# A change to a kernel

A Trainium2 kernel in raw Bass. Each change is traced through the code before it is run; then its result is given, and at the end why.

## The inputs

From the reference program:

~~~python
D_MODEL = 1024
BATCH = 1
SEQ = 256
DEPTH = 1
CTX_LEN = 256
GRID_W = 64
D_MIX = D_MODEL
HEAD_DIM = 64
D_POOL = D_MIX // 4
D_RWKV = (D_MIX - D_POOL) // 2
D_HGRN = D_MIX - D_POOL - D_RWKV
POOL_WINDOWS = (2, 4, 8, 16)
N_POOL_GROUPS = len(POOL_WINDOWS)
POOL_GROUP = D_POOL // N_POOL_GROUPS
H_RWKV = D_RWKV // HEAD_DIM
H_HGRN = D_HGRN // HEAD_DIM
LORA_W = 64
LORA_A = 64
N_DIR = 2
HGRN_CHUNK = 32
D_RWKV_IN = 3 * D_RWKV + N_DIR * (LORA_W + LORA_A)
D_IN = D_POOL + D_RWKV_IN + 2 * D_HGRN + N_DIR * D_HGRN + D_MIX
ALPHA = float((2 * DEPTH) ** 0.25)
BETA = float((8 * DEPTH) ** -0.25)
LN_EPS = 1e-5
GN_EPS = 64e-5
RMS_EPS = 1e-6
DEPTH_2 = 2
SB_HEADS = 8
FOX_HEADS = 8
DSA_HEADS = 8
DSA_KV_HEADS = 2
DSA_GROUP = DSA_HEADS // DSA_KV_HEADS
IDX_HEADS = 4
IDX_DIM = 64
BRANCH_WIDTH = SB_HEADS * HEAD_DIM
N_BRANCH = 3
D_FF = 4 * D_MODEL
ROPE_THETA = 500000.0
ROT_DIM = HEAD_DIM // 4
Q_BLOCK = 128
TOPK_MAX = 256
NORM_EPS = 1e-6
COL_TOTAL = sum(COL_SIZES)
def setup_inputs(seed=0):
    out = dict(first_inputs(seed))
    for name, value in second_inputs(seed + 1).items():
        if name != "x":
            out[name + "_2"] = value
    return out
def setup_inputs(seed=0):
    import zlib
    import numpy as np
    out = dict(_drawn_inputs(seed))
    spreads = {}
    factors = {'rwkv_a0': 4.52,
     'rwkv_gn_g': 3.821,
     'rwkv_gn_b': 5.895,
     'hgrn_norm_g': 3.7,
     'g_final_2': 7.443,
     'pool_scale': 3.165}
    for name, (base, spread) in spreads.items():
        noise = np.random.default_rng([zlib.crc32(name.encode()), seed]).standard_normal(out[name].shape)
        drawn = base * np.exp(spread * noise) if base else spread * noise
        out[name] = jnp.asarray(drawn.astype(out[name].dtype))
    for name, factor in factors.items():
        out[name] = (out[name] * factor).astype(out[name].dtype)
    return out
~~~

## The kernel

This version passes the check below. Parts that the changes do not touch are left out, as marked.

~~~python
import collections
from contextlib import ExitStack
import numpy as np
import concourse.bass as bass
from concourse import mybir
F32 = mybir.dt.float32
I32 = mybir.dt.int32
ALU = mybir.AluOpType
ACT = mybir.ActivationFunctionType
AX = mybir.AxisListType.X
P = 128
D = 1024
KT = D // P
T = 256
HALF = 64
MODC = 3 * D
N_RW = 384
JT = N_RW // P
# ... lines 19 to 29 left out
SLOTS = 3
NB = 8
CONST = {}
FIRST_CONST = 3 * P
def constants():
# ... lines 35 to 53 left out
    for g, win in enumerate((2, 4, 8, 16)):
        left, right = win // 2, win - 1 - win // 2
        row, x = np.arange(P) // 64, np.arange(P) % 64
        lo, hi = np.maximum(x - left, 0), np.minimum(x + right, 63)
# ... lines 58 to 75 left out
STACK_A = [("mod_b", 24), ("rwkv_w0", 6), ("rwkv_a0", 6), ("rwkv_k_k", 3), ("rwkv_k_a", 3), ("rwkv_r_k", 6),
           ("rwkv_gn_g", 3), ("rwkv_gn_b", 3), ("hgrn_lb_logits", 6), ("hgrn_norm_g", 3), ("pool_scale", 2),
           ("ln_g", 8), ("ln_b", 8), ("rwkv_shift", 33)]
STACK_B = [("g_mix_2", 16), ("g_mlp_2", 16), ("g_final_2", 8)]
ROWS_A = sum(n for _, n in STACK_A)
ROWS_B = sum(n for _, n in STACK_B)
COL = {}
for _n, (_name, _rows) in enumerate(STACK_A + STACK_B):
# ... lines 84 to 93 stand in the diff
            [(0, 0, 512)], [(0, 512, 512)], [(0, 1024, 512)],
            [(0, 1536, 512)], [(0, 2048, 512)], [(0, 2560, 512)]] + [[(0, 4172 + 512 * n, 512)] for n in range(6)]
N_IN = len(LAYER_IN)
# ... lines 97 to 106 stand in the diff
        self.filled = sem(name + "_filled")
        self.emptied = {"A": sem(name + "_emptied_act"), "D": sem(name + "_emptied_dve")}
        self.at = {g: k for k, (g, _) in enumerate(plan) if g}
        self.n_filled = sum(1 for g, _ in plan if g)
        self.n_emptied = {e: sum(1 for g, x in plan if g and x == e) for e in "AD"}
        assert not loops or len(plan) % banks == 0
    def bank(self, g):
        return self.first + self.at[g] % self.banks
    def _full(self, g):
        return sum(1 for x, _ in self.plan[:self.at[g] + 1] if x)
    def _empty(self, g):
        e = self.plan[self.at[g]][1]
        return e, sum(1 for x, y in self.plan[:self.at[g] + 1] if x and y == e)
    def start(self, eng, which):
        if self.loops:
            sem, n = (self.filled, self.n_filled) if which == "P" else (self.emptied[which], self.n_emptied[which])
            eng.sem_inc(sem, n)
    def wait_filled(self, eng, g, it=0, before=0):
        n = self._full(g) + (0 if before or not self.loops else self.n_filled)
        eng.wait_ge(self.filled, it * self.n_filled + n)
    def wait_emptied(self, eng, g, it=0, before=0):
        e, n = self._empty(g)
        n += 0 if before or not self.loops else self.n_emptied[e]
        eng.wait_ge(self.emptied[e], it * self.n_emptied[e] + n)
    def wait_free(self, pe, g, it=0):
        k, before = self.at[g] - self.banks, 0
        while k < 0 or not self.plan[k][0]:
            if k < 0:
                if not self.loops or before:
                    return
                k, before = k + len(self.plan), 1
            else:
                k -= self.banks
        self.wait_emptied(pe, self.plan[k][0], it, before)
    def wait_all(self, eng):
        for e in "AD":
            if self.n_emptied[e]:
                eng.wait_ge(self.emptied[e], self.n_emptied[e] * (self.loops + 1 if self.loops else 1))
class Pool:
    def __init__(self, sem, name, plan, first, banks):
        self.filled = sem(name + "_filled")
        self.emptied = {"A": sem(name + "_emptied_act"), "D": sem(name + "_emptied_dve")}
        self.first, self.at, self.fill, self.empty, self.before = first, {}, {}, {}, {}
        at, held, met = 0, [None] * banks, {"A": 0, "D": 0}
        for g, e, n in plan:
            at = (at + at % n) % banks
            met[e] += 1
            self.at[g], self.fill[g], self.empty[g] = at, len(self.fill) + 1, (e, met[e])
            self.before[g] = [h for h in held[at:at + n] if h]
            held[at:at + n] = [g] * n
            at = (at + n) % banks
        self.met = met
    def bank(self, g):
        return self.first + self.at[g]
    def wait_filled(self, eng, g):
        eng.wait_ge(self.filled, self.fill[g])
    def wait_emptied(self, eng, g):
        e, n = self.empty[g]
        eng.wait_ge(self.emptied[e], n)
    def wait_free(self, pe, g):
        for e in "AD":
            last = [self.empty[h][1] for h in self.before[g] if self.empty[h][0] == e]
            if last:
                pe.wait_ge(self.emptied[e], max(last))
    def wait_all(self, eng):
# ... lines 172 to 188 stand in the diff
        steps.append((x, met[x] // n, met[x] % n))
# ... lines 190 to 193 left out
def run_streams(**streams):
    for x, _, _ in order_of_streams():
        next(streams[x])
# ... lines 197 to 205 stand in the diff
    "I": [x for l in range(1, 7) for x in ([(f"i{l}{d}", "A", 1) for d in range(2)],
                                           [(f"{y}{l}{d}", "D", 1) for d in range(2) for y in ("xt" if l < 6 else "x")])],
# ... lines 208 to 216 left out
def pool_of(x, j, k):
# ... lines 218 to 221 left out
    return {"T": "tail", "E": "prepare", "Y": "prepare", "N": "hgrn", "Q": "hgrn", "H": "hgrn", "M": "out"}.get(x, "rwkv")
def plan_of(pool):
# ... lines 224 to 233 stand in the diff
def plan_layer():
    p = [("ss1", "A", 1), ("qc0", "A", 1), ("qc1", "A", 1), ("kc", "A", 1), ("qi", "A", 1), ("vc", "A", 1), ("ki", "A", 1), ("wi", "D", 1),
# ... lines 236 to 253 left out
    def wait_filled(self, eng, g, l):
        Pool.wait_filled(self, eng, (g, l))
    def wait_emptied(self, eng, g, l):
        Pool.wait_emptied(self, eng, (g, l))
    def wait_free(self, pe, g, l):
        Pool.wait_free(self, pe, (g, l))
    def bank(self, g, l):
        return Pool.bank(self, (g, l))
# ... lines 262 to 266 left out
def build(nc, a, out, first=True, second=True, dump=None):
    ctx = ExitStack()
    with ctx:
        sems = {}
        def sem(name):
            if name not in sems:
                sems[name] = ctx.enter_context(nc.semaphore(name))
            return sems[name]
        arena = ctx.enter_context(nc.sbuf_tensor("arena", [P, 207 * 256], F32))
        top = [0]
        def take(n, shape=None):
            v = arena[:, top[0]:top[0] + n]
            top[0] += n
            assert top[0] <= 207 * 256, top[0]
            if shape:
                names = "abcd"[:len(shape)]
                v = v.rearrange("p (" + " ".join(names) + ") -> p " + " ".join(names),
                                **{x: s for x, s in zip(names, shape)})
            return v
        psum = ctx.enter_context(nc.psum_tensor("psum", [P, NB, 512], F32))
        ring = take(SLOTS * KT * 512, (SLOTS, KT, 512))
        const = take(N_CONST)
        cols = take(ROWS_A + ROWS_B)
        xr = take(KT * T, (KT, T))
        cos, sin = take(T), take(T)
# ... lines 292 to 298 left out
        def cst(name):
            o, n, of_layers = CONST[name]
            return (const2 if of_layers else const)[:, o:o + n]
# ... lines 302 to 305 left out
        us = take(11 * 512, (11, 512))
# ... lines 307 to 315 left out
        modc = take(48, (24, 2))
        silu_c = take(16, (KT, 2))
# ... lines 318 to 321 left out
        pos_i = take(T).bitcast(I32)
        dmid, nmid, ecol = take(8, (2, 4)), take(8, (2, 4)), take(16, (2, 2, 4))
        share = top[0]
        hq = take(JT * T, (JT, T))
        hi = take(JT * 512, (JT, 512))
        hz = take(6 * 512, (6, 512))
# ... lines 328 to 335 left out
        se = take(2 * T, (2, T))
# ... lines 337 to 346 left out
        cross = iback.rearrange("p (h d t) -> p h d t", h=2, d=2)
# ... lines 348 to 355 stand in the diff
        assert top[0] <= late
# ... lines 357 to 363 stand in the diff
        top[0] = late
        xt = take(KT * 512, (KT, 512))
        pv = take(2 * T, (2, T))
        pooled = take(2 * T, (2, T))
        top[0] = base
        ht = take(KT * T, (KT, T))
        gt = take(24 * T, (24, T))
# ... lines 371 to 400 left out
        assert KT * T + 32 * T <= (2 * KT + 36) * T
        raw = arena[:, raw0:raw0 + KT * T].rearrange("p (k t) -> p k t", t=T)
        gfb = arena[:, raw0 + 4 * T:raw0 + 8 * T]
        fin = arena[:, base + KT * T:base + KT * T + 2 * D].rearrange("p (m n) -> p m n", m=2)
        setup = Banks(sem, "setup", PLAN_SETUP)
        tl = Pool(sem, "tail", plan_of("tail"), 0, 4)
        rw = Pool(sem, "rwkv", plan_of("rwkv"), 0, 4)
        ep = Pool(sem, "prepare", plan_of("prepare"), 4, 2)
        hg = Pool(sem, "hgrn", plan_of("hgrn"), 6, 2)
        wo = Pool(sem, "mixed_out", [(f"wo{n}", "D", 1) for n in range(4)], 4, 4)
        rd = Banks(sem, "read", PLAN_READ)
        ly = LayerPool(sem, "layer", [((g, l), e, n) for l in range(LAYERS) for g, e, n in plan_layer()], 0, NB)
        en = Banks(sem, "end", PLAN_END)
        s_slot = [sem(f"slot{s}_landed") for s in range(SLOTS)]
        s_used = sem("chunks_used")
        s_const = sem("constants_landed")
        s_tables = sem("tables_landed")
        s_in = sem("inputs_landed")
        s_out = sem("out_landed")
        def bank(b, g, l=None):
            return psum[:, b.bank(g) if l is None else b.bank(g, l), :]
        def two(b, g, n0=0, n1=512, rows=slice(0, P), l=None):
# ... lines 423 to 434 left out
        def ht_flat(k):
            return ht[:, k, :]
# ... lines 437 to 443 stand in the diff
            return dict(xr=xr, ht=ht)
        N_SMALL = len(STACK_A) + len(STACK_B) + 6
        block = ctx.enter_context(nc.Block())
# ... lines 447 to 473 stand in the diff
                else:
                    before, end = divmod(l * LAYER_CHUNKS + i - SLOTS, LAYER_CHUNKS)
                    if CHUNK_ENDS[end]:
                        ly.wait_filled(sp, CHUNK_ENDS[end], before)
                    else:
                        sp.wait_ge(sem("down_read"), 6 * before + (end - 28 - (end > 31)) + 1)
                for dst, src in pieces:
                    sp.dma_start(dst, src).then_inc(s_slot[n % SLOTS], 16)
# ... lines 482 to 562 left out
        def prepare_tensor(pe, j, take_bank, turn):
            for x, w, src in (("w", wup, us[:, 9, :]), ("a", aup, us[:, 10, :])):
                if x == "w" and j == 0:
                    pe.wait_ge(sem("tanh_ready"), 1)
# ... lines 567 to 570 left out
                    yield
# ... lines 572 to 578 stand in the diff
            for d in range(2):
                mm = pe.matmul(b[:, 0:T], cst("blocks"), bt[:, d, :], start=d == 0, stop=d == 1)
# ... lines 581 to 583 left out
        def score_tensor(pe, j, take_bank, turn):
# ... lines 585 to 596 left out
            if j == 0:
                tl.wait_all(pe)
# ... lines 599 to 1014 left out
        def _(pe):
            ident, ones, blocks = cst("ident"), cst("ones"), cst("blocks")
            def used():
                pe.drain().then_inc(s_used, 1)
            def take_bank(b, g, it=None):
                if it is None:
                    b.wait_free(pe, g)
                else:
                    b.wait_free(pe, g, it)
                return bank(b, g, it)
            def turn(dst, src):
                n = src.shape[0]
                return pe.transpose(dst, src, ident[0:n, 0:n])
            def parameter_columns():
                pe.wait_ge(s_in, 16 * N_SMALL)
                for g, st, n in (("colsA", stackA, ROWS_A), ("colsB", stackB, ROWS_B)):
                    turn(take_bank(setup, g)[:, 0:n], st[0:n, :]).then_inc(setup.filled, 1)
            def raw_latent():
                pe.wait_ge(sem("x_landed"), 32)
                for g in range(4):
                    b = take_bank(setup, f"xr{g}")
                    for k in range(2):
                        for m in range(2):
                            o = k * T + m * P
                            mm = turn(b[:, o:o + P], x4[:, 2 + m, (2 * g + k) * P:(2 * g + k + 1) * P])
                    mm.then_inc(setup.filled, 1)
            pe.wait_ge(s_const, 16)
            pe.wait_ge(sem("c_landed"), 32)
# ... lines 1043 to 1088 stand in the diff
                        for t in range(2):
                            for k in range(KT):
# ... lines 1091 to 1097 stand in the diff
                            mm = pe.matmul(b[:, 0:T], xt[:, k, T + m * P:T + (m + 1) * P], w[:, k, 0:T], start=k == 0, stop=k == KT - 1)
# ... lines 1099 to 1110 stand in the diff
                        for gg in range(2):
                            g = 2 * n + gg
                            for m in range(2):
                                mm = pe.matmul(b[gg * HALF:(gg + 1) * HALF, m * P:(m + 1) * P], pv[:, m, g * HALF:(g + 1) * HALF],
# ... lines 1115 to 1122 stand in the diff
                        tl.wait_emptied(pe, f"pool{n}_0")
                        for gg in range(2):
# ... lines 1125 to 1130 stand in the diff
                    yield
                run_streams(T=tail_tensor(), E=turns_of(prepare_tensor, pe, take_bank, turn), S=turns_of(score_tensor, pe, take_bank, turn),
                            L=turns_of(full_tensor, pe, take_bank, turn), I=turns_of(inverse_tensor, pe, take_bank, turn),
                            C=turns_of(chain_tensor, pe, take_bank, turn), Y=turns_of(read_tensor, pe, take_bank, turn),
                            H=turns_of(hgrn_tensor, pe, take_bank, turn), Q=turns_of(hgrn_out_tensor, pe, take_bank, turn),
# ... lines 1136 to 1142 stand in the diff
                                       skip_group_check=True)
# ... lines 1144 to 1158 left out
            else:
                pe.sem_inc(s_used, len(FIRST))
                pe.wait_ge(setup.emptied["D"], 1)
                pe.sem_inc(setup.filled, 4)
# ... lines 1163 to 1260 left out
        def prepare_scalar(act, j, copy, done, emptied):
# ... lines 1262 to 1288 left out
            act.drain()
# ... lines 1290 to 1293 left out
            for d in range(2):
                act.wait_ge(sem("e_cumulated"), 2 * j + d + 1)
                for c in range(4):
                    q = slice(c * P, (c + 1) * P)
                    act.activation(sw[:, d, q], sw[:, d, q], ACT.Exp, scale=-DECAY, bias=dmid[:, d, c:c + 1])
                    if c >= 2:
# ... lines 1300 to 1305 stand in the diff
                done("e_decays")
# ... lines 1307 to 1309 left out
        def score_scalar(act, j, copy, done, emptied):
            if j == 0:
                act.wait_ge(sem("zeroed"), 1)
            def tokens(g, dst):
# ... lines 1314 to 1412 left out
        def _(act):
            def copy(dst, src, scale=1.0):
                return act.activation(dst, src, ACT.Copy, scale=scale)
            def done(name):
                act.drain().then_inc(sem(name), 1)
            def emptied(b, ins):
# ... lines 1419 to 1432 stand in the diff
                done("silu_ready")
# ... lines 1434 to 1445 stand in the diff
                        ins = act.activation(xt[:, k, s * T:(s + 1) * T], b[:, s * T:(s + 1) * T], ACT.Identity,
                                             bias=modc[:, k, 1 - s:2 - s], scale=modc[:, KT + k, 1 - s:2 - s])
                    emptied(setup, ins)
# ... lines 1449 to 1489 stand in the diff
                            Y=turns_of(read_scalar, act, copy, done, emptied), H=turns_of(hgrn_scalar, act, copy, done, emptied),
                            Q=turns_of(hgrn_out_scalar, act, copy, done, emptied), N=turns_of(rwkv_out_scalar, act, copy, done, emptied),
                            M=nothing(len(GROUPS["M"])))
                act.activation(rstd_ln[:, 0:1], one_, ACT.Ln)
                for k in range(KT):
                    act.wait_ge(sem("centred"), k + 1)
                    act.activation(sq[:, k, :], xr[:, k, :], ACT.Square).then_inc(sem("ln_squared"), 1)
                rd.wait_filled(act, "lnvar")
                emptied(rd, act.activation(rstd_ln, bank(rd, "lnvar")[:, 0:T], ACT.Ln, bias=eps(LN_EPS), scale=1.0 / D))
                act.drain()
# ... lines 1500 to 1516 left out
        def gained(dve, gain, ready, ks):
            for k in ks:
                dve.tensor_scalar(raw[:, k, :], xr[:, k, :], gain[:, k:k + 1], None, ALU.mult).then_inc(sem(ready), 1)
        def normed(dve, fence, ready):
            dve.reciprocal(rsq, rsq)
# ... lines 1522 to 1535 stand in the diff
            dve.wait_ge(sem("lb_exp"), 1)
# ... lines 1537 to 1541 left out
            fence()
# ... lines 1543 to 1549 stand in the diff
                if t < JT:
# ... lines 1551 to 1560 left out
            for d in range(2):
                o = COL["rwkv_r_k"] + JT * d
                dve.tensor_copy(rc[:, :, 3 + d:4 + d], cols[:, o:o + JT].unsqueeze(2))
            fence()
# ... lines 1565 to 1579 stand in the diff
                        S=turns_of(score_vector, dve, done, emptied, bc, fence), L=turns_of(full_vector, dve, done, emptied, bc, fence),
                        I=turns_of(inverse_vector, dve, done, emptied, bc, fence), C=turns_of(chain_vector, dve, done, emptied, bc, fence),
                        Y=turns_of(read_vector, dve, done, emptied, bc, fence), H=turns_of(hgrn_vector, dve, done, emptied, bc, fence),
# ... lines 1583 to 1585 left out
            for n in range(4):
                wo.wait_filled(dve, f"wo{n}")
                for t in range(2):
                    k = 2 * n + t
                    ins = dve.scalar_tensor_tensor(xr[:, k, :], bank(wo, f"wo{n}")[:, t * T:(t + 1) * T], modc[:, 2 * KT + k, 0:1],
                                                   xr[:, k, :], ALU.mult, ALU.add)
                    ins.then_inc(sem("summed"), 1)
            rd.wait_filled(dve, "lnsum")
            fence()
            for k in range(KT):
                dve.scalar_tensor_tensor(xr[:, k, :], bank(rd, "lnsum")[:, 0:T], -1.0 / D, xr[:, k, :], ALU.mult, ALU.add).then_inc(
                    sem("centred"), 1)
            fence()
            dve.sem_inc(rd.emptied["D"], 1)
            dve.wait_ge(sem("ln_scaled"), 1)
            gain = cols[:, COL["g_mix_2"]:COL["g_mix_2"] + KT]
# ... lines 1602 to 1606 left out
        def prepare_vector(dve, j, done, emptied, bc, fence):
# ... lines 1608 to 1640 left out
            done("e_bonus")
# ... lines 1642 to 1647 stand in the diff
                dve.scalar_tensor_tensor(la[:, d, :], la[:, d, :], -1.0, cl[:, d, :], ALU.mult, ALU.mult)
# ... lines 1649 to 1967 left out
        def _(dve):
            def done(name):
                dve.drain().then_inc(sem(name), 1)
            def emptied(b, ins):
                ins.then_inc(b.emptied["D"], 1)
# ... lines 1973 to 1982 left out
            setup.wait_filled(dve, "colsC")
            emptied(setup, dve.tensor_copy(ccol, bank(setup, "colsC")[:, 0:16].rearrange("p (s k) -> p s k", s=2)))
            done("c_columns")
            dve.wait_ge(sem("x_landed"), 32)
# ... lines 1987 to 1993 left out
            for g in range(4):
                setup.wait_filled(dve, f"xr{g}")
                emptied(setup, dve.tensor_copy(xr[:, 2 * g:2 * g + 2, :], bank(setup, f"xr{g}").rearrange("p (a t) -> p a t", a=2)))
            if first:
                dve.wait_ge(sem("std_ready"), 1)
                dve.reciprocal(rstd4, rstd4)
                fence()
# ... lines 2001 to 2029 stand in the diff
            emptied(setup, dve.tensor_copy(cols[:, ROWS_A:], bank(setup, "colsB")[:, 0:ROWS_B]))
# ... lines 2031 to 2033 left out
            else:
                dve.sem_inc(sem("residual_ready"), KT)
# ... lines 2036 to 2071 left out
~~~

## The check

Each version is built for the chip and then run in the instruction-level simulator with its race detector on. The run must end, and the outputs must be finite and agree with the reference within bounds. A version can fail by a data race, a semaphore race, a deadlock, NaN or inf, wrong values, a read of memory that it has not written, or a refusal by the build. The simulator fills memory that was never written with NaN and refuses most reads of bytes that still belong to an earlier tile.

## Change 1, to the kernel above

~~~diff
--- before.py
+++ after.py
@@ -84,10 +84,11 @@
     COL[_name] = sum(n for _, n in (STACK_A + STACK_B)[:_n])
 def rows_of(w, k0, k1, c0, c1):
     return w[k0 * P:k1 * P, c0:c1].rearrange("(k p) n -> p k n", p=P)
-FIRST = ([("mod_w", 512 * n, 512 * n + 512) for n in range(6)]
-         + [("w_in", a, b) for a, b in ((256, 768), (768, 1280), (1280, 1664), (1664, 2176), (2176, 2688),
-                                        (2688, 3200), (0, 256), (3200, 3712), (3712, 4224))]
-         + [("w_out", 0, 512), ("w_out", 512, 1024)])
+FIRST = [("mod_w", 0, 512, 0), ("mod_w", 512, 1024, 1), ("mod_w", 1024, 1536, 2), ("mod_w", 1536, 2048, 0),
+         ("w_in", 256, 768, 1), ("w_in", 768, 1280, 2), ("w_in", 1280, 1664, 0),
+         ("w_in", 1664, 2176, 2), ("w_in", 2176, 2688, 0), ("w_in", 2688, 3200, 2),
+         ("w_in", 0, 256, 0), ("mod_w", 2048, 2560, 2), ("mod_w", 2560, 3072, 0), ("w_in", 3200, 3712, 2), ("w_in", 3712, 4224, 0),
+         ("w_out", 0, 512, 1), ("w_out", 512, 1024, 0)]
 LAYER_IN = [[(0, 3080, 512)],
             [(0, 3592, 64), (64, 3592, 64), (128, 3656, 64), (192, 3656, 64), (256, 3848, 256)],
             [(0, 3720, 128), (128, 4104, 64), (192, 4104, 64), (256, 4168, 4), (260, 3072, 8), (324, 3072, 8)],
@@ -97,10 +98,12 @@
 LAYER_CHUNKS = N_IN + 3 + 2 + 8 + 8
 assert LAYER_CHUNKS % SLOTS == 0
 PIECES = [1] * len(FIRST) + [len(x) for x in LAYER_IN] + [1] * (LAYER_CHUNKS - N_IN)
+SLOT = [x[3] for x in FIRST] + [n % SLOTS for n in range(len(FIRST), len(FIRST) + LAYER_CHUNKS)]
 def landed(n):
-    return 16 * sum(PIECES[m] for m in range(n % SLOTS, n + 1, SLOTS))
+    return 16 * sum(PIECES[m] for m in range(n + 1) if SLOT[m] == SLOT[n])
 SLOT_PER_LAYER = [16 * sum(PIECES[len(FIRST) + i] for i in range(LAYER_CHUNKS) if (len(FIRST) + i) % SLOTS == s)
                   for s in range(SLOTS)]
+USERS_BEFORE = [max([m for m in range(n) if SLOT[m] == SLOT[n]], default=-1) + 1 for n in range(len(FIRST) + SLOTS)]
 class Banks:
     def __init__(self, sem, name, plan, loops=0, first=0, banks=NB):
         self.plan, self.loops, self.first, self.banks = plan, loops, first, banks
@@ -172,17 +175,17 @@
         for e in "AD":
             if self.met[e]:
                 eng.wait_ge(self.emptied[e], self.met[e])
-TAIL = "TETETEETEEHEHTEHEHTHETH"
+TAIL = "TTETETTTTTTTTETETEETEEHTETEHTHTHTETHTEH"
 def order_of_streams():
     turns, steps = list(TAIL), []
     for j in range(JT):
         more = j + 1 < JT
-        turns += list("SSS" + "ILHIHILHIHILHIHL")
+        turns += list("SSS" + "ILHILHILHILH")
         if more:
             n = "N" if j else ""
-            turns += list(f"IEQ{n}IEQ{n}IEQ{n}IEIEQ{n}EQ{n}IEQ{n}" + "CECHCHECHCHECHCHC" + "Y")
+            turns += list("IEHIEH" + f"IEQ{n}IEQ{n}IQ{n}IEQ{n}IEQ{n}IQ{n}" + "CECEHCEHCEHCHCHECHCE" + "Y")
         else:
-            turns += list("IQNIQNIQNIQNQNIQNIM" + "CMCMCMCMCMCMCMCM" + "YMNNMNMNNMMMMN")
+            turns += list("IHIH" + "IQNIQNIQNIQNIQNIQNM" + "CMCMCMCMCMCMCMCM" + "YMNNMNMNNMMMMN")
     met = collections.Counter()
     for x in turns:
         n = len(GROUPS[x])
@@ -197,9 +200,10 @@
     for x in streams.values():
         assert next(x, None) is None
 GROUPS = {
-    "T": [[("pv0", "D", 1), ("pv1", "D", 1)], [("g0", "A", 1)], [("g1", "A", 1)], [("pool0", "A", 1), ("pool1", "A", 1)],
-          [("g2", "A", 1)], [("pmix0", "D", 1), ("pmix1", "D", 1)], [("g3", "A", 1)]],
-    "E": [[("w0", "A", 1), ("w1", "A", 1)], [("a0", "A", 1), ("a1", "A", 1), ("kk", "A", 1)], [], [], [], [], [], [], [("bonus", "D", 1)], []],
+    "T": [[(f"fh{t}", "A", 1)] for t in range(12)]
+         + [[("pv0", "D", 1), ("pv1", "D", 1)], [("gt0", "D", 1)], [("pool0", "A", 1), ("pool1", "A", 1)], [("gt1", "D", 1)],
+            [("g0", "A", 1)], [("g1", "A", 1)], [("pmix0", "D", 1), ("pmix1", "D", 1)], [("g2", "A", 1)], [("g3", "A", 1)]],
+    "E": [[("w0", "A", 1), ("w1", "A", 1)], [("a0", "A", 1), ("a1", "A", 1), ("kk", "A", 1)], [], [], [], [], [], [], [], [], [("bonus", "D", 1)], []],
     "S": [[("vtok", "A", 1)] + [(f"{x}{d}", "A", 1) for d in range(2) for x in ("ktok", "btok")],
           [(f"{x}{d}", e, 2) for d in range(2) for x, e in (("up", "D"), ("low", "A"))], [(f"t0{d}", "A", 1) for d in range(2)]],
     "L": [[(f"lk{d}", "D", 2)] for d in range(2)] + [[(f"akb{d}", "D", 2)] for d in range(2)],
@@ -224,10 +228,9 @@
     return [(f"{g}_{j}", e, n) for x, j, k in order_of_streams() for g, e, n in GROUPS[x][k] if pool_of(x, j, k) == pool]
 def padded(plan, banks=NB):
     return plan + [(None, None)] * (-len(plan) % banks)
-PLAN_SETUP = ([("colsC", "D")] + [(f"mod{n}", "A") for n in range(4)] + [(f"xr{g}", "D") for g in range(4)]
-              + [(f"mod{n}", "A") for n in range(4, 6)]
-              + [("colsA", "D"), ("colsB", "D"), ("modT", "D")] + [(f"xt{k}", "A") for k in range(KT)]
-              + [(f"u{t}", "D") for t in range(11)] + [(f"fh{t}", "A") for t in range(12)])
+XT = [(f"xt{k}", "AD"[k % 2]) for k in range(KT)]
+PLAN_SETUP = ([("colsC", "D"), ("mod0", "A"), ("mod1", "A")] + [(f"xr{g}", "D") for g in range(4)] + [("mod2", "A")] + XT[:4]
+              + [("mod3", "A"), ("colsA", "D"), ("colsB", "D"), ("modT", "D")] + XT[4:] + [(f"u{t}", "D") for t in range(11)])
 PLAN_READ = [("lnsum", "D"), ("lnvar", "A")]
 PAIRS = [(x, p) for x in "BAC" for p in range(HEADS // 2)]
 FOX_ROWS = 72
@@ -348,8 +351,8 @@
         ktok, hstate = take(4 * P, (2, 2, P)), take(2 * P, (2, P))
         end_first = top[0]
         slots = [ring[:, n].rearrange("p k n -> p (k n)") for n in range(SLOTS)]
-        sw, la, cl, km = [slots[0][:, n * 1024:(n + 1) * 1024].rearrange("p (d t) -> p d t", d=2) for n in range(4)]
-        nd, n6, xh, xth = [slots[1][:, n * 1024:(n + 1) * 1024].rearrange("p (d u t) -> p d u t", d=2, t=HALF) for n in range(4)]
+        sw, la, cl, km = [slots[1][:, n * 1024:(n + 1) * 1024].rearrange("p (d t) -> p d t", d=2) for n in range(4)]
+        nd, n6, xh, xth = [slots[0][:, n * 1024:(n + 1) * 1024].rearrange("p (d u t) -> p d u t", d=2, t=HALF) for n in range(4)]
         xf, lkm = [slots[2][:, n * 2048:(n + 1) * 2048].rearrange("p (d u t) -> p d u t", d=2, t=P) for n in range(2)]
         top[0] = safe
         rstd_ln = take(T)
@@ -357,7 +360,7 @@
         top[0] = share
         x4 = take(4 * D, (4, D))
         stackA, stackB, stackC = take(P), take(P), take(P)
-        mrow = take(MODC)
+        mrow = take(2 * D)
         stats = take(4 * 12, (4, 2, 6))
         mv = take(8, (4, 2))
         assert top[0] <= late
@@ -437,7 +440,7 @@
         def seqs(ap):
             return ap.rearrange("p (s t) -> p s t", t=T)
         def use_chunk(pe, n, l=0):
-            s = n % SLOTS
+            s = SLOT[n]
             pe.wait_ge(s_slot[s], l * SLOT_PER_LAYER[s] + landed(n))
             return ring[:, s]
         def vars_of():
@@ -447,27 +450,28 @@
         @block.sync
         def _(sp):
             sp.dma_start(const[:, 0:FIRST_CONST], a["const"][:, 0:FIRST_CONST]).then_inc(s_const, 16)
-            for n, (w, c0, c1) in enumerate(FIRST):
-                if not first:
-                    sp.sem_inc(s_slot[n % SLOTS], 16)
-                    if n == 1:
-                        sp.dma_start(const[:, FIRST_CONST:], a["const"][:, FIRST_CONST:]).then_inc(s_tables, 16)
-                    continue
-                if n >= SLOTS:
-                    sp.wait_ge(s_used, n - SLOTS + 1)
+            for n, (w, c0, c1, s) in enumerate(FIRST):
+                if USERS_BEFORE[n]:
+                    sp.wait_ge(s_used, USERS_BEFORE[n])
+                if n == 2:
+                    for i, name in enumerate(("ctx", "x")):
+                        sp.dma_start(x4[:, 2 * i:2 * i + 2, :], a[name][0].rearrange("(m p) d -> p m d", p=P)).then_inc(sem("x_landed"), 16)
+                if n == 6:
+                    sp.dma_start(const[:, FIRST_CONST:], a["const"][:, FIRST_CONST:]).then_inc(s_tables, 16)
                 if n == 15:
                     ep.wait_filled(sp, f"btok1_{JT - 1}")
                     rw.wait_filled(sp, f"akb1_{JT - 1}")
                 if n == 16:
                     rw.wait_emptied(sp, f"x61_{JT - 1}")
-                sp.dma_start(ring[:, n % SLOTS, :, 0:c1 - c0], rows_of(a[w][0], 0, KT, c0, c1)).then_inc(
-                    s_slot[n % SLOTS], 16)
-                if n == 1:
-                    sp.dma_start(const[:, FIRST_CONST:], a["const"][:, FIRST_CONST:]).then_inc(s_tables, 16)
+                k0 = 0
+                if n == 0:
+                    k0 = KT // 2
+                    sp.dma_start(ring[:, s, 0:k0, 0:c1 - c0], rows_of(a[w][0], 0, k0, c0, c1)).then_inc(sem("first_half_landed"), 16)
+                sp.dma_start(ring[:, s, k0:KT, 0:c1 - c0], rows_of(a[w][0], k0, KT, c0, c1)).then_inc(s_slot[s], 16)
             def chunk(l, i, pieces):
                 n = len(FIRST) + i
                 if l == 0 and i < SLOTS:
-                    sp.wait_ge(s_used, n - SLOTS + 1)
+                    sp.wait_ge(s_used, USERS_BEFORE[n])
                     if i == 0:
                         rw.wait_emptied(sp, f"u31_{JT - 1}")
                         rw.wait_filled(sp, f"y_{JT - 1}")
@@ -572,7 +576,7 @@
             pe.wait_ge(sem("e_squared"), j + 1)
             pe.matmul(take_bank(ep, f"kk_{j}"), cst("blocks"), rn, start=True, stop=True).then_inc(ep.filled, 1)
             yield
-            for _ in range(6):
+            for _ in range(8):
                 yield
             pe.wait_ge(sem("e_bonus"), j + 1)
             b = take_bank(ep, f"bonus_{j}")
@@ -1043,46 +1047,49 @@
             turn(take_bank(setup, "colsC")[:, 0:16], stackC[0:16, :]).then_inc(setup.filled, 1)
             if first:
                 pe.wait_ge(sem("silu_ready"), 1)
-                for n in range(6):
-                    if n == 4:
-                        raw_latent()
-                    w = use_chunk(pe, n)
+                def modulation(n):
+                    w = ring[:, SLOT[n]]
                     b = take_bank(setup, f"mod{n}")
                     for k in range(KT):
+                        if n == 0 and k == 0:
+                            pe.wait_ge(sem("first_half_landed"), 16)
+                        elif k == (0 if n else KT // 2):
+                            use_chunk(pe, n)
                         mm = pe.matmul(b[0:2, :], silu_c[:, k, :], w[:, k, :], start=k == 0, stop=k == KT - 1)
                     mm.then_inc(setup.filled, 1)
                     used()
+                def normalised(ks):
+                    for k in ks:
+                        b = take_bank(setup, f"xt{k}")
+                        for m in range(4):
+                            mm = turn(b[:, m * P:(m + 1) * P], x4[:, m, k * P:(k + 1) * P])
+                        mm.then_inc(setup.filled, 1)
+                modulation(0)
+                modulation(1)
+                raw_latent()
+                modulation(2)
+                pe.wait_ge(sem("tokens_normalised"), 1)
+                normalised(range(KT // 2))
+                modulation(3)
                 parameter_columns()
                 b = take_bank(setup, "modT")
-                setup.wait_emptied(pe, "mod5")
-                for t in range(24):
+                setup.wait_emptied(pe, "mod3")
+                for t in range(2 * KT):
                     mm = turn(b[:, 2 * t:2 * t + 2], mrow[0:2, t * P:(t + 1) * P])
                 mm.then_inc(setup.filled, 1)
-                pe.wait_ge(s_tables, 16)
-                pe.wait_ge(sem("tokens_normalised"), 1)
-                for k in range(KT):
-                    b = take_bank(setup, f"xt{k}")
-                    for m in range(4):
-                        mm = turn(b[:, m * P:(m + 1) * P], x4[:, m, k * P:(k + 1) * P])
-                    mm.then_inc(setup.filled, 1)
-                def project(g, w, c0, n0=0, n1=512):
-                    b = take_bank(setup, g)
+                normalised(range(KT // 2, KT))
+                def project(b, t, n, w, c0):
+                    n0 = T if t < JT else 0
                     for k in range(KT):
-                        if g == "u0":
+                        if n == 4 and t == 0:
                             setup.wait_emptied(pe, f"xt{k}")
-                        mm = pe.matmul(b[:, n0:n1], w[:, k, c0:c0 + P], xt[:, k, n0:n1], start=k == 0, stop=k == KT - 1)
+                        mm = pe.matmul(b[:, n0:512], w[:, k, c0:c0 + P], xt[:, k, n0:512], start=k == 0, stop=k == KT - 1)
                     return mm
                 for chunk in range(3):
-                    w = use_chunk(pe, 6 + chunk)
+                    w = use_chunk(pe, 4 + chunk)
                     for t in range(4 if chunk < 2 else 3):
-                        project(f"u{4 * chunk + t}", w, t * P, T if 4 * chunk + t < JT else 0).then_inc(setup.filled, 1)
+                        project(take_bank(setup, f"u{4 * chunk + t}"), 4 * chunk + t, 4 + chunk, w, t * P).then_inc(setup.filled, 1)
                     used()
-                for chunk in range(3):
-                    w = use_chunk(pe, 9 + chunk)
-                    for t in range(4):
-                        project(f"fh{4 * chunk + t}", w, t * P, T if 4 * chunk + t < JT else 0).then_inc(setup.filled, 1)
-                    used()
-                setup.wait_all(pe)
                 def tail_tensor():
                     def gate(n, w):
                         b = take_bank(tl, f"g{n}_0")
@@ -1091,7 +1098,24 @@
                                 mm = pe.matmul(b[:, t * T:(t + 1) * T], w[:, k, (2 * (n % 2) + t) * P:(2 * (n % 2) + t + 1) * P],
                                                xt[:, k, T:2 * T], start=k == 0, stop=k == KT - 1)
                         mm.then_inc(tl.filled, 1)
-                    w = use_chunk(pe, 12)
+                    for t in range(12):
+                        if t == 0:
+                            setup.wait_emptied(pe, "u7")
+                        if t % 4 == 0:
+                            w = use_chunk(pe, 7 + t // 4)
+                        project(take_bank(tl, f"fh{t}_0"), t, 7 + t // 4, w, t % 4 * P).then_inc(tl.filled, 1)
+                        if t % 4 == 3:
+                            used()
+                        yield
+                    def gain(i):
+                        w = use_chunk(pe, 11 + i)
+                        b = take_bank(tl, f"gt{i}_0")
+                        for n in range(4):
+                            for k in range(KT):
+                                mm = pe.matmul(b[:, 2 * n:2 * n + 2], w[:, k, n * P:(n + 1) * P], silu_c[:, k, :], start=k == 0, stop=k == KT - 1)
+                        mm.then_inc(tl.filled, 1)
+                        used()
+                    w = use_chunk(pe, 10)
                     for m in range(2):
                         b = take_bank(tl, f"pv{m}_0")
                         for k in range(KT):
@@ -1099,12 +1123,9 @@
                         mm.then_inc(tl.filled, 1)
                     used()
                     yield
-                    w = use_chunk(pe, 13)
-                    gate(0, w)
+                    gain(0)
                     yield
-                    gate(1, w)
-                    used()
-                    yield
+                    pe.wait_ge(s_tables, 16)
                     tl.wait_emptied(pe, "pv1_0")
                     for n in range(2):
                         b = take_bank(tl, f"pool{n}_0")
@@ -1115,8 +1136,13 @@
                                                cst(f"pool{g}"), start=True, stop=True)
                         mm.then_inc(tl.filled, 1)
                     yield
-                    w = use_chunk(pe, 14)
-                    gate(2, w)
+                    gain(1)
+                    yield
+                    w = use_chunk(pe, 13)
+                    gate(0, w)
+                    yield
+                    gate(1, w)
+                    used()
                     yield
                     for n in range(2):
                         b = take_bank(tl, f"pmix{n}_0")
@@ -1125,6 +1151,9 @@
                             h = slice(gg * HALF, (gg + 1) * HALF)
                             mm = pe.matmul(b[h, 0:T], pw[h, n, :], pooled[h, n, :], start=True, stop=True)
                         mm.then_inc(tl.filled, 1)
+                    yield
+                    w = use_chunk(pe, 14)
+                    gate(2, w)
                     yield
                     gate(3, w)
                     used()
@@ -1136,7 +1165,7 @@
                             N=turns_of(rwkv_out_tensor, pe, take_bank, turn), M=mixed_out_tensor(pe))
                 pe.wait_ge(sem("y_mixed"), JT)
                 for n in range(4):
-                    w = ring[:, (15 + n // 2) % SLOTS]
+                    w = ring[:, SLOT[15 + n // 2]]
                     for t in range(2):
                         c = (2 * (n % 2) + t) * P
                         mm = pe.matmul(bank(wo, f"wo{n}")[:, t * T:(t + 1) * T], w[:, 4, c:c + P], mix[:, 4, :], start=False, stop=True,
@@ -1300,6 +1329,7 @@
                         act.activation(pl[:, d, (c - 2) * P:(c - 1) * P], cl[:, d, q], ACT.Exp, scale=-DECAY, bias=dmid[:, d, c:c + 1])
                 act.activation(ecol[:, j % 2, d], ecol[:, j % 2, d], ACT.Exp)
                 act.drain()
+                yield
                 for c in range(4):
                     q = slice(c * P, (c + 1) * P)
                     act.activation(cl[:, d, q], cl[:, d, q], ACT.Exp, scale=DECAY, bias=nmid[:, d, c:c + 1])
@@ -1419,14 +1449,12 @@
                 ins.then_inc(b.emptied["A"], 1)
             def angles():
                 act.wait_ge(sem("angles_ready"), 1)
-                act.activation(sin, ht_flat(0), ACT.Sin)
-                act.activation(cos, ht_flat(1), ACT.Sin)
+                act.activation(sin, se[:, 0, :], ACT.Sin)
+                act.activation(cos, se[:, 1, :], ACT.Sin)
                 done("rotary_ready")
             for n, name in enumerate(("c", "c_ctx")):
                 v = a[name] if name == "c_ctx" else a[name].rearrange("b n -> (b n)")
                 act.dma_start(stackC[KT * n:KT * (n + 1), :], v.rearrange("(t p) -> t p", p=P)).then_inc(sem("c_landed"), 16)
-            for n, name in enumerate(("ctx", "x")):
-                act.dma_start(x4[:, 2 * n:2 * n + 2, :], a[name][0].rearrange("(m p) d -> p m d", p=P)).then_inc(sem("x_landed"), 16)
             if first:
                 act.wait_ge(sem("c_columns"), 1)
                 act.activation(silu_c, ccol.rearrange("p s k -> p k s"), ACT.Silu)
@@ -1434,12 +1462,11 @@
                 act.wait_ge(sem("stats_ready"), 1)
                 act.activation(rstd4.unsqueeze(2), mv[:, :, 1:2], ACT.Sqrt, bias=eps(LN_EPS))
                 done("std_ready")
-                for n in range(6):
+                for n in range(4):
                     setup.wait_filled(act, f"mod{n}")
                     emptied(setup, copy(mrow[0:2, 512 * n:512 * n + 512], bank(setup, f"mod{n}")[0:2, :]))
-                angles()
                 act.wait_ge(sem("modulation_ready"), 1)
-                for k in range(KT):
+                for k in range(0, KT, 2):
                     setup.wait_filled(act, f"xt{k}")
                     b = bank(setup, f"xt{k}")
                     for s in range(2):
@@ -1449,41 +1476,42 @@
                 act.wait_ge(sem("lb_shifted"), 1)
                 act.activation(lbw, lbw, ACT.Exp)
                 done("lb_exp")
-                for t in range(12):
-                    if t == 4:
-                        act.wait_ge(sem("shifted"), 1)
-                        act.activation(us[:, 9, :], us[:, 9, :], ACT.Tanh)
-                        done("tanh_ready")
-                    setup.wait_filled(act, f"fh{t}")
-                    b = bank(setup, f"fh{t}")
-                    if t < 3:
-                        ins = copy(hq[:, t, :], b[:, T:2 * T])
-                    elif t < 6:
-                        ins = copy(hi[:, t - 3, :], b)
-                    else:
-                        ins = copy(hz[:, t - 6, :], b)
-                    emptied(setup, ins)
+                angles()
+                act.wait_ge(sem("shifted"), 1)
+                act.activation(us[:, 9, :], us[:, 9, :], ACT.Tanh)
+                done("tanh_ready")
                 def tail_scalar():
                     def gate(n):
                         tl.wait_filled(act, f"g{n}_0")
                         emptied(tl, act.activation(mix[:, 2 * n:2 * n + 2, :], bank(tl, f"g{n}_0").rearrange("p (a t) -> p a t", a=2), ACT.Silu))
+                    for t in range(12):
+                        tl.wait_filled(act, f"fh{t}_0")
+                        b = bank(tl, f"fh{t}_0")
+                        if t < 3:
+                            ins = copy(hq[:, t, :], b[:, T:2 * T])
+                        elif t < 6:
+                            ins = copy(hi[:, t - 3, :], b)
+                        else:
+                            ins = copy(hz[:, t - 6, :], b)
+                        emptied(tl, ins)
+                        yield
+                    yield
+                    yield
+                    for n in range(2):
+                        tl.wait_filled(act, f"pool{n}_0")
+                        emptied(tl, copy(pooled[:, n, :], bank(tl, f"pool{n}_0")[:, 0:T]))
+                    yield
                     yield
                     gate(0)
                     yield
                     gate(1)
                     yield
-                    for n in range(2):
-                        tl.wait_filled(act, f"pool{n}_0")
-                        emptied(tl, copy(pooled[:, n, :], bank(tl, f"pool{n}_0")[:, 0:T]))
                     yield
                     gate(2)
-                    yield
                     yield
                     gate(3)
                     yield
                 act.wait_ge(sem("columns_ready"), 1)
-                act.wait_ge(s_used, 13)
-                act.drain()
                 run_streams(T=tail_scalar(), E=turns_of(prepare_scalar, act, copy, done, emptied),
                             S=turns_of(score_scalar, act, copy, done, emptied), L=turns_of(full_scalar, act, copy, done, emptied),
                             I=turns_of(inverse_scalar, act, copy, done, emptied), C=turns_of(chain_scalar, act, copy, done, emptied),
@@ -1522,14 +1550,44 @@
             fence()
             for k in range(KT):
                 dve.tensor_tensor(ht[:, k, :], raw[:, k, :], rsq, ALU.mult).then_inc(sem(ready), 1)
+        def angles_vector(dve, done, fence):
+            dve.wait_ge(s_tables, 16)
+            ang, turns = se[:, 0, :], se[:, 1, :]
+            dve.tensor_copy(ang, pos_i)
+            fence()
+            dve.tensor_scalar(ang, ang, cst("freq"), None, ALU.mult)
+            fence()
+            dve.tensor_scalar(turns, ang, float(0.5 / np.pi), None, ALU.mult)
+            big = float(3 << 22)
+            for x in (big, -big):
+                fence()
+                dve.tensor_scalar(turns, turns, x, None, ALU.add)
+            two_pi_hi = 6.28125
+            for x in (two_pi_hi, float(2 * np.pi - two_pi_hi)):
+                fence()
+                dve.scalar_tensor_tensor(ang, turns, -x, ang, ALU.mult, ALU.add)
+            fence()
+            dve.tensor_scalar(ang, ang, 3.1415925, -3.1415925, ALU.min, ALU.max)
+            fence()
+            dve.scalar_tensor_tensor(turns, ang, -1.0, ang, ALU.mult, ALU.max)
+            fence()
+            dve.tensor_scalar(turns, turns, -1.0, float(np.pi / 2), ALU.mult, ALU.add)
+            done("angles_ready")
         def first_vector(dve, done, emptied, bc, fence):
             setup.wait_filled(dve, "modT")
             mb = cols[:, COL["mod_b"]:COL["mod_b"] + 24]
-            emptied(setup, dve.tensor_tensor(modc, bank(setup, "modT")[:, 0:48].rearrange("p (a b) -> p a b", b=2),
-                                             mb.unsqueeze(2).to_broadcast([P, 24, 2]), ALU.add))
+            emptied(setup, dve.tensor_tensor(modc[:, 0:2 * KT], bank(setup, "modT")[:, 0:4 * KT].rearrange("p (a b) -> p a b", b=2),
+                                             mb[:, 0:2 * KT].unsqueeze(2).to_broadcast([P, 2 * KT, 2]), ALU.add))
             fence()
             dve.tensor_scalar(modc[:, KT:2 * KT, :], modc[:, KT:2 * KT, :], 1.0, None, ALU.add)
             done("modulation_ready")
+            for k in range(1, KT, 2):
+                setup.wait_filled(dve, f"xt{k}")
+                b = bank(setup, f"xt{k}")
+                for s in range(2):
+                    ins = dve.tensor_scalar(xt[:, k, s * T:(s + 1) * T], b[:, s * T:(s + 1) * T], modc[:, KT + k, 1 - s:2 - s],
+                                            modc[:, k, 1 - s:2 - s], ALU.mult, ALU.add)
+                emptied(setup, ins)
             lg = cols[:, COL["hgrn_lb_logits"]:COL["hgrn_lb_logits"] + 6]
             dve.tensor_tensor(lbw, lg, lg, ALU.subtract)
             done("lb_shifted")
@@ -1543,7 +1601,7 @@
             dve.tensor_scalar(lbc[:, :, 0:1], lbw.unsqueeze(2), 0.0, None, ALU.max)
             fence()
             dve.tensor_scalar(lbc[:, :, 1:2], lbc[:, :, 0:1], -1.0, 1.0, ALU.mult, ALU.add)
-            dve.wait_ge(sem("rotary_ready"), 1)
+            angles_vector(dve, done, fence)
             for t in range(11):
                 setup.wait_filled(dve, f"u{t}")
                 b, u = seqs(bank(setup, f"u{t}")), seqs(us[:, t, :])
@@ -1565,15 +1623,29 @@
             dve.tensor_scalar(rc[:, :, 2:3], rc[:, :, 2:3], -1.0, 1.0, ALU.mult, ALU.add)
             done("columns_ready")
             def tail_vector():
+                def gain(i):
+                    tl.wait_filled(dve, f"gt{i}_0")
+                    r = slice(2 * KT + 4 * i, 2 * KT + 4 * i + 4)
+                    emptied(tl, dve.tensor_tensor(modc[:, r], bank(tl, f"gt{i}_0")[:, 0:8].rearrange("p (a b) -> p a b", b=2),
+                                                  mb[:, r].unsqueeze(2).to_broadcast([P, 4, 2]), ALU.add))
+                for _ in range(12):
+                    yield
                 for m in range(2):
                     tl.wait_filled(dve, f"pv{m}_0")
                     emptied(tl, dve.tensor_copy(pv[:, m, :], bank(tl, f"pv{m}_0")[:, 0:T]))
-                for _ in range(5):
-                    yield
+                yield
+                gain(0)
+                yield
+                yield
+                gain(1)
+                yield
+                yield
+                yield
                 for n in range(2):
                     tl.wait_filled(dve, f"pmix{n}_0")
                     emptied(tl, dve.scalar_tensor_tensor(mix[:, n, :], bank(tl, f"pmix{n}_0")[:, 0:T], col("pool_scale", n),
                                                          mix[:, n, :], ALU.mult, ALU.mult))
+                yield
                 yield
                 yield
             run_streams(T=tail_vector(), E=turns_of(prepare_vector, dve, done, emptied, bc, fence),
@@ -1642,6 +1714,7 @@
             yield
             for d in range(2):
                 dve.tensor_tensor(la[:, d, :], kn, la[:, d, :], ALU.mult)
+                yield
                 dve.wait_ge(sem("e_decays"), 2 * j + d + 1)
                 dve.tensor_tensor(km[:, d, :], km[:, d, :], cl[:, d, :], ALU.mult)
                 fence()
@@ -2001,29 +2074,6 @@
                 for i in range(4):
                     dve.tensor_scalar(x4[:, i, :], x4[:, i, :], mv[:, i, 0:1], rstd4[:, i:i + 1], ALU.subtract, ALU.mult)
                 done("tokens_normalised")
-            dve.wait_ge(s_tables, 16)
-            dve.wait_ge(s_in, 16 * N_SMALL)
-            ang, turns = ht[:, 0, :], ht[:, 1, :]
-            dve.tensor_copy(ang, pos_i)
-            fence()
-            dve.tensor_scalar(ang, ang, cst("freq"), None, ALU.mult)
-            fence()
-            dve.tensor_scalar(turns, ang, float(0.5 / np.pi), None, ALU.mult)
-            big = float(3 << 22)
-            for x in (big, -big):
-                fence()
-                dve.tensor_scalar(turns, turns, x, None, ALU.add)
-            two_pi_hi = 6.28125
-            for x in (two_pi_hi, float(2 * np.pi - two_pi_hi)):
-                fence()
-                dve.scalar_tensor_tensor(ang, turns, -x, ang, ALU.mult, ALU.add)
-            fence()
-            dve.tensor_scalar(ang, ang, 3.1415925, -3.1415925, ALU.min, ALU.max)
-            fence()
-            dve.scalar_tensor_tensor(turns, ang, -1.0, ang, ALU.mult, ALU.max)
-            fence()
-            dve.tensor_scalar(turns, turns, -1.0, float(np.pi / 2), ALU.mult, ALU.add)
-            done("angles_ready")
             setup.wait_filled(dve, "colsA")
             emptied(setup, dve.tensor_copy(cols[:, 0:ROWS_A], bank(setup, "colsA")[:, 0:ROWS_A]))
             setup.wait_filled(dve, "colsB")
~~~

### Trace

1. Hunks in order.
- `FIRST` carries explicit slots and moves two mod_w chunks to indices 11 and 12. `landed`, `USERS_BEFORE` and `use_chunk` follow `SLOT`.
- TAIL and turn strings change; `fh*` moves from setup to the tail pool with `gt0`, `gt1`; E gains two groups. `PLAN_SETUP` is reordered and xt alternates A and D.
- Slots 0 and 1 swap scratch views; `mrow` shrinks to 2*D.
- SP loads x and ctx, splits chunk 0, and loses the `not first` branch.
- PE setup and tail are reordered; angles move into `se`; ACT loses its `s_used` wait and drain; DVE gets odd xt and the gains.

2. Slots by chunk 0..16: 0,1,2,0,1,2,0,2,0,2,0,2,0,2,0,1,0. `USERS_BEFORE` for 3..16: 1,2,3,4,6,7,8,9,10,11,12,13,5,15; for 17,18,19: 14,17,16. PE calls `used()` for 0,1,2,3, then 4,5,6, then 7,8,9 at t=3,7,11, then 10, gain 11, gain 12, 13, 14. The count therefore equals the chunk index plus one, and every refill waits for its own predecessor's reader. The calls for 15 and 16 are left out.

3. Does chunk 0 count correctly? The first half raises `first_half_landed`; only the second raises slot 0, so slot 0 reaches 16 = `landed(0)`. PE waits for the first at k=0 and the second at k=4. Chunk 3 waits for 32, chunk 6 for 48. One semaphore is not met by two transfers in flight on the same slot, since each refill follows a reader.

4. Stream lengths. T in TAIL: three, then eight, then ten more, 21; `GROUPS["T"]` is 12+9=21. E in TAIL is 12; later blocks give 2+4 and 6, also 12. Groups are 2+8+1+1=12. H: 6 in TAIL, then 4+2 per block and 6 in each C part but the last, 36 in all, as before. I: 4+2+6=12. C stays 8, Q 6, L 4. N and M keep their counts.

5. Tail yields. PE: 12, pv 13, gain0 14, pool 15, gain1 16, gates 17 and 18, pmix 19, gates 20 and 21. ACT: 12, two empty, pool 15, empty 16, gates 17 and 18, empty 19, gates 20 and 21. DVE: 12, pv 13, gain0 14, empty 15, gain1 16, two empty, pmix 19, two more. They line up. E adds two yields on each engine, one per d on ACT and DVE, and range 8 on PE.

6. Setup banks: colsC 0, mod0 1, mod1 2, xr 3-6, mod2 7, xt0-3 0-3, mod3 4, colsA 5, colsB 6, modT 7, xt4-7 0-3, u0-3 4-7, u4-7 0-3, u8-10 4-6. Is there a cycle? xt4 waits for xt0 emptied, which needs `modulation_ready`, hence modT; PE fills modT before xt4. None.

7. `setup.wait_all(pe)` is gone. The tail pool uses banks 0-3, whose last setup users are u4-u7; `setup.wait_emptied(pe, "u7")` covers them because DVE empties in order. The prepare pool takes banks 4 and 5, last held by u8 and u9. E's first matmul waits for `tanh_ready`, which follows ACT's wait for `shifted`. Where `shifted` is raised is left out; it must follow u9 at least.

8. xt operands: DVE reads one PSUM tensor with two pointer scalars of the same dtype, computing x*scale+shift, the same affine as ACT. u0 waits for each xt's own emptier, so both engines' halves are covered.

9. Who makes `pos_i` and tables visible once the `s_in` wait is removed? DVE reads colsA after PE passed `pe.wait_ge(s_in, 16 * N_SMALL)`, and `angles_vector` waits for `s_tables`. ACT inherits both through `angles_ready`, PE through the u emptied counts. Sin reads `se` in the share region, after the mrow transposes and x4 turns, since DVE has seen modT and xt7 filled. Later writers of `se` are left out; DVE no longer waits for `rotary_ready`, but ACT's Sin reads precede `tanh_ready`.

10. Scratch. sw, la, cl and km now lie in slot 1, whose chunk 4 is read before any `w0` fill, so dropping ACT's wait for 13 loses nothing. Chunk 15 in slot 1 still waits for btok1 and akb1. nd, n6, xh and xth lie in slot 0 after chunk 14; chunk 16 waits for x61 emptied. The `zeroed` writer's wait is left out. `tl.wait_all(pe)` guards PE only.

11. fh copies write hq, hi, hz over x4 after fh0 filled, past all x4 reads. The dropped ACT drain before streams matters for hz; E turns with `done` drains stand between T12 and the first H.

12. Gains: the eight columns of bank `gt` come from four complete start/stop groups, run one after another. The Trainium skill's PSUM page says a new start clears bits, not data, so finished columns stay. Chunk 11 holds columns 2048..2559, tiles 16..19, matching `2 * KT + 4 * i`. Orientation [128,2] agrees with modT's.

13. pmix on DVE reads `mix[:, 0:2]`, written by ACT's gate 0. Formerly gate 0 preceded the pool copies, and PE's wait for `pool` emptied ordered it. Now the pool copies come first. Tail banks: pv 0,1; gt0 2; pool 3,0; gt1 1; g0 2; g1 3; pmix 0,1. pmix0 waits for pool1 and pmix1 for gt1, so neither implies gate 0.

14. Does another path order it? Between T17 (gate 0) and T19 every engine runs H turns 3 and 4. An ACT increment in those turns, seen by PE or DVE, would order gate 0. The hgrn bodies are left out, so this remains open; ACT and DVE exchange results there in the usual pattern of `done` and `emptied`, but no printed line shows it.

15. `mrow` ends at 2048 columns and copies reach exactly that. With `first=False` SP would now load and wait on streams that do not run; the defaults are both true.

16. Weighing: the counts, banks and slots close. The riskiest access is DVE's read of `mix[:, n]` in pmix, which no printed line closes; only the left-out H turns between T17 and T19 can. A race there would be met first, ahead of any wrong value. No certain fault was found, so the forecast is a pass with that race as the main doubt.

Verdict before the run: it passes the check (chance of passing: 72 in 100).

### Result

The version deadlocked.

~~~text
DeadlockException: Deadlock detected!
simulate(): machine quiescent with 45 timeline(s) still parked — deadlock:
  core 0 I-294: parked on SemWait { wait: SyncWait { sync_type: semaphore, id: 130, ant_name: Some("chunks_used"), wait_mode: sem_ge_imm, wait_value: Some(15), wait_reg: None }, receive_overhead_ns: 35 }
  core 0 I-394: parked on SemWait { wait: SyncWait { sync_type: semaphore, id: 101, ant_name: Some("setup_emptied_act"), wait_mode: sem_ge_imm, wait_value: Some(6), wait_reg: None }, receive_overhead_ns: 29 }
[cut]
~~~

## Trying a fix

The message shows a wait for `setup_emptied_act` at 6, and one for `chunks_used` at 15; the rest is cut. `_empty` ranks in fill order, and `PLAN_SETUP` now has ACT entries mod0, mod1, mod2, xt0, xt2, mod3, so PE's `setup.wait_emptied(pe, "mod3")` asks for 6. ACT empties mod0 to mod3 first, reaches 4, then waits for `modulation_ready`, which needs modT, filled after that wait. The `XT[:4]` placed before mod3 set it off; the wait for 15 is likely a consequence. The same slip releases xt4 at ACT count 4, which is mod3, and xt5 at DVE count 6, which is colsA. Counts must follow the emptying order. A separate order mends every such wait and keeps the early transposes; moving them back would not.

~~~diff
--- before.py
+++ after.py
@@ -120,5 +120,7 @@
     def _empty(self, g):
         e = self.plan[self.at[g]][1]
-        return e, sum(1 for x, y in self.plan[:self.at[g] + 1] if x and y == e)
+        order = EMPTIED_SETUP if self.plan is PLAN_SETUP else self.plan
+        k = [x for x, _ in order].index(g)
+        return e, sum(1 for x, y in order[:k + 1] if x and y == e)
     def start(self, eng, which):
         if self.loops:
@@ -232,4 +234,5 @@
 PLAN_SETUP = ([("colsC", "D"), ("mod0", "A"), ("mod1", "A")] + [(f"xr{g}", "D") for g in range(4)] + [("mod2", "A")] + XT[:4]
               + [("mod3", "A"), ("colsA", "D"), ("colsB", "D"), ("modT", "D")] + XT[4:] + [(f"u{t}", "D") for t in range(11)])
+EMPTIED_SETUP = sorted(PLAN_SETUP, key=lambda x: 2 * (x[0][0] == "u") + (x in XT))
 PLAN_READ = [("lnsum", "D"), ("lnvar", "A")]
 PAIRS = [(x, p) for x in "BAC" for p in range(HEADS // 2)]
~~~

ACT counts become mod0 to mod3 at 1 to 4 and the even xt at 5 to 8; DVE counts become colsA 6, colsB 7, modT 8 and the odd xt at 9 to 12. PE then passes mod3 at 4, and xt4 and xt5 wait for their true readers. Fill counts and banks stay. The main risk is a second fault behind the deadlock, chiefly the unclosed read of `mix` by pmix in step 13, or one in left-out lines. Chance of passing: 77 in 100.

The patched version failed with a data race.

~~~text
RaceCondition: Single-core race (core 0)
READ(arena) without proper synchronization with prior op WRITE(arena) which is Activation instruction #35, but this READ is only synchronized with Activation instructions through #33.
Prior Instruction I-7615 : ACT Activation wait:S[tail_filled]>=10 out=[dt.float32@arena_set+33278:[[52992, 128], [1, 512]]] in=[dt.float32@psum_set+512:[[4096, 128], [1, 512]], 0, 1, 0] func=ActivationFunctionType.Copy  update:S[tail_emptied_act]++1
Current Instruction I-7624 : ACT Activation out=[dt.float32@arena_set+39165:[[52992, 128], [-1, 256]]] in=[dt.float32@arena_set+33278:[[52992, 128], [1, 256]], 0, 1, 0] func=ActivationFunctionType.Sigmoid 
~~~

### A second try, on top of the first

The deadlock of the first try is gone, and a race that it hid now shows. ACT's copy of fh9 (`tail_filled` at 10) writes `hz[:, 3, :]`; a left-out ACT Sigmoid reads it, ordered only through Activation 33. The copies at T8, T9 and T10 are consecutive, so 35 is fh9 and 33 likely fh7, which PE waits for before fh11. The change moved the copies into `tail_scalar` and removed the `act.drain()` before `run_streams`, which had fenced them. A repair supplies a drain after the copies: one after fh9, lest the reader come before T12, and one after fh11 for the rest. Another printed order was lost likewise: gate 0 used to precede the pool copies that PE waits for, so pmix's DVE read of `mix` needs a wait for `g0_0`.

~~~diff
--- before.py
+++ after.py
@@ -1498,4 +1498,6 @@
                             ins = copy(hz[:, t - 6, :], b)
                         emptied(tl, ins)
+                        if t in (9, 11):
+                            act.drain()
                         yield
                     yield
@@ -1645,4 +1647,5 @@
                 yield
                 yield
+                tl.wait_emptied(dve, "g0_0")
                 for n in range(2):
                     tl.wait_filled(dve, f"pmix{n}_0")
~~~

The first drain completes the copies of fh0 to fh9 before the Sigmoid, the second all twelve before any later ACT read. The DVE wait asks for an ACT turn two T turns earlier, so it should close no cycle, and neither edit changes a semaphore count. Bank order and space are untouched. What remains is a further race or a wrong value in left-out H, Q or E lines, where the removed `setup.wait_all(pe)` or the wait for 13 used to order an access. Chance of passing: 70 in 100.

The patched version passed the check.

The last run confirms that both reported faults are gone; the patched version was not run on a chip. The two patches together cure them. No run tested either drain or the DVE wait alone. "needs a wait for `g0_0`" is too strong: no run reported that read. The places of the drains rest on a guess about the left-out Sigmoid; one drain after fh11, before its yield, may suffice.

## Why change 1 failed

The rule that decides the deadlock comes from `_empty`: a tile's number is its rank among its engine's entries, so it names that tile's release only if the engine releases in that order. Before the change all six mod entries preceded every xt, and ACT took them in that order.

A chip would hang too: the increments that the same immediate wait still needs stand behind ACT's wait for `modulation_ready`, which needs modT, filled after that wait, and the Trainium skill's page on debugging hangs names unsatisfiable semaphore waits as a cause.

The race has a second rule: program order on one engine does not by itself make a write visible to that engine's later read; a drain or a wait on the write's completion must stand between. Bank reuse orders only the copies whose release PE waited for, and fh9 was not yet among them.

The trace in hindsight. Step 6 went wrong. It followed tile names and took a wait on a tile to mean that tile's own release. It computed no number and did not visit `setup.wait_emptied(pe, "mod3")`.

Step 8 is false for the same reason: "u0 waits for each xt's own emptier". Had PE gone on, u0 could have read xt early, and a refill of an xt bank could have come before its read; this was not run. Step 16's "the counts, banks and slots close" is false as to the counts.

Step 11 saw that the dropped ACT drain matters for `hz`, then relied on drains "between T12 and the first H". The second run shows that none of them stood between the fh9 copy and the Sigmoid. Which turn holds the Sigmoid is left out. Step 16 named only the pmix read as the main doubt, and the race came elsewhere.

Step 13's question about pmix and gate 0 stays open: no run reported that read, and the patched version orders it. The slot and `USERS_BEFORE` numbers of step 2 recount correctly.

To carry over. When a bank plan that derives semaphore counts from its order is rearranged, list each emptying engine's releases in its own program order beside the plan's order, and compute the number behind every `wait_emptied`, above all one placed before the work that engine is itself waiting for. When a drain is removed, name for each write that it fenced the reader and the drain or wait that now stands between them.
